# A change to a kernel

A Trainium2 kernel in raw Bass. Each change is traced through the code before it is run; then its result is given, and at the end why.

## The inputs

From the reference program:

~~~python
D_MODEL = 1024
BATCH = 1
SEQ = 128
DEPTH = 2
DEC_BATCH = 1
DEC_SEQ = 1024
PAST_LEN = 128
GRID_W = 64
N_MIXERS = 3
N_SC = len(range(0, DEPTH, N_MIXERS))
N_MLA = len(range(1, DEPTH, N_MIXERS))
N_HY = len(range(2, DEPTH, N_MIXERS))
D_FF = 4 * D_MODEL
MOD_CHUNKS = 6
EPS = 1e-6
N_HEADS = 16
QK_NOPE = 64
ROPE_DIM = 32
AXIS_ROPE = ROPE_DIM // 2
QK_DIM = QK_NOPE + ROPE_DIM
V_DIM = 64
Q_RANK = 384
KV_RANK = 256
ROPE_THETA = 10000.0
Q_BLOCK = 128
HY_EMB = 33
HY_BANDS = (HY_EMB - 1) // 2
HY_ORDER = 64
HY_TARGET = 1e-2
HY_FAST = 0.3
HY_SLOW = 1.5
kernel_name = 'hybrid_conv_mla_hyena_diffusion_step'
F32 = jnp.float32
~~~

The reference program's inputs, by name, type and shape:

~~~text
x_prompt: float32 [1, 128, 1024]
x_sample: float32 [1, 1024, 1024]
cache_ckv: float32 [1, 1, 128, 256]
cache_kpe: float32 [1, 1, 128, 32]
c: float32 [1, 1024]
c_ctx: float32 [1024]
norm1_g: float32 [2, 1024]
norm2_g: float32 [2, 1024]
mod_w: float32 [2, 1024, 6144]
mod_b: float32 [2, 6144]
mlp_w1: float32 [2, 1024, 4096]
mlp_w2: float32 [2, 4096, 1024]
sc_w_in: float32 [1, 1024, 3072]
sc_conv_w: float32 [1, 3, 1024]
sc_conv_b: float32 [1, 1024]
sc_w_out: float32 [1, 1024, 1024]
mla_w_dq: float32 [1, 1024, 384]
mla_q_norm_g: float32 [1, 384]
mla_w_uq: float32 [1, 384, 1536]
mla_w_dkv: float32 [1, 1024, 288]
mla_kv_norm_g: float32 [1, 256]
mla_w_ukv: float32 [1, 256, 2048]
mla_qn_g: float32 [1, 96]
mla_kn_g: float32 [1, 96]
mla_w_o: float32 [1, 1024, 1024]
hy_w_in: float32 [0, 1024, 3072]
hy_conv_w: float32 [0, 3, 3072]
hy_conv_b: float32 [0, 3072]
hy_f_w0: float32 [0, 33, 64]
hy_f_b0: float32 [0, 64]
hy_f_w1: float32 [0, 64, 64]
hy_f_b1: float32 [0, 64]
hy_f_w2: float32 [0, 64, 64]
hy_f_b2: float32 [0, 64]
hy_f_w3: float32 [0, 64, 2048]
hy_sin_freq: float32 [0, 64]
hy_bias: float32 [0, 1024]
hy_w_out: float32 [0, 1024, 1024]
~~~

## The kernel

This version passes the check below. Parts that the changes do not touch are left out, as marked.

~~~python
from contextlib import ExitStack
import concourse.bass as bass
from concourse import mybir
from concourse.alu_op_type import AluOpType as ALU
ACT = mybir.ActivationFunctionType
AX_X = mybir.AxisListType.X
F32 = mybir.dt.float32
F32R = mybir.dt.float32r
ds = bass.ds
P = 128
D = 1024
KT = D // P
NS, NP = 1024, 128
N = NS + NP
NT = N // P
TB = 384
BANK = 512
# ... lines 18 to 20 left out
MODS = 6 * KT
# ... lines 22 to 24 left out
HEADS, NOPE, ROPE, QK, VD = 16, 64, 32, 96, 64
QR, KVR = 384, 256
QT, CT = QR // P, KVR // P
KEYS = N + 128
KTILES = KEYS // P
PROMPT_K, CACHE_K = 8, 9
# ... lines 31 to 47 left out
SKEW = 2
QUERY_UNITS = 5
ROWS_FREE = 5
# ... lines 51 to 56 stand in the diff
MLP_BLOCKS = CHUNKS * BLOCKS_CHUNK
B_IN = 0
B_OUT = B_IN + BLOCKS_IN
B_MLP0 = B_OUT + BLOCKS_OUT
B_LAT = B_MLP0 + MLP_BLOCKS
B_ATT = B_LAT + QT + CT + 1
B_WO = B_ATT + 2 * PAIRS
B_MLP1 = B_WO + BLOCKS_OUT
B_END = B_MLP1 + MLP_BLOCKS
VEC = {}
# ... lines 67 to 69 left out
    VEC[_name] = (_row, _row + _rows)
    _row += _rows
VROWS = _row
def block_words(b):
    if B_ATT <= b < B_WO:
        return QT * 2 * QK + CT * 2 * NOPE if (b - B_ATT) % 2 == 0 else CT * 2 * VD
# ... lines 76 to 78 left out
def block_stages(b):
    if B_ATT <= b < B_WO:
        return 0
    for start in (B_MLP0, B_MLP1):
# ... lines 83 to 89 stand in the diff
U_V, U_TURN, U_QK, U_MAX = 3, 6, 8, 1
U_PAIR = U_V + U_TURN + U_QK + U_MAX + U_TURN + U_MAX
U_LEAD = U_QK + U_TURN + U_MAX
def attention_released(b):
    p, odd = divmod(b - B_ATT, 2)
# ... lines 95 to 99 left out
        self.at, self.step, self.i = dict(at), {}, None
# ... lines 101 to 115 left out
def build(nc, T, outs):
    y_t, new_ckv, new_kpe = outs
    with ExitStack() as ctx:
# ... lines 119 to 139 left out
        trig = at("trig", [P, 2, NT, ROPE], F32, cursor[0] - 2 * D * 4)
        kpe_rot = at("kpe_rot", [P, KTILES, ROPE], F32, cursor[0] - 2 * D * 4 + 2 * NT * ROPE * 4)
        sums = at("sums", [P, N], F32, cursor[0] - N * 4)
# ... lines 143 to 148 left out
        rstd = new("rstd", [P, N])
        rot_cos, rot_sin, rot_a, rot_b = (
            at(f"rot{k}", [P, NT, ROPE], F32, cursor[0] - N * 4 + k * NT * ROPE * 4) for k in range(4))
        kpe = new("kpe", [P, KTILES, ROPE])
        kpe_sq = new("kpe_sq", [P, KTILES])
        g_q = new("g_q", [P, QK])
        g_k = new("g_k", [P, QK])
# ... lines 156 to 165 left out
        ql = at("ql", [P, QT, N], F32, G0)
        ckv = at("ckv", [P, CT, KEYS], F32, G0 + QT * N * 4)
# ... lines 168 to 173 left out
        ql_hi = at("ql_hi", [P, QT, N], F32R, H0)
        ql_lo = at("ql_lo", [P, QT, N], F32R, H0 + QT * N * 4)
        ckv_hi = at("ckv_hi", [P, CT, KEYS], F32R, H0 + 2 * QT * N * 4)
        ckv_lo = at("ckv_lo", [P, CT, KEYS], F32R, H0 + 2 * QT * N * 4 + CT * KEYS * 4)
# ... lines 178 to 193 left out
        p32, p_lo, p_hi = [], [], []
# ... lines 195 to 198 left out
        junk = new("junk", [P, KTILES * ROPE])
# ... lines 200 to 203 left out
        ps = nc.alloc_psum_tensor("ps", [P, 8 * BANK], F32)
# ... lines 205 to 217 left out
        def norm_tile(t):
            return ps[:, 6 * BANK + t % 8 * P:6 * BANK + (t % 8 + 1) * P]
# ... lines 220 to 241 left out
        mod_done = sem("mod_done")
# ... lines 243 to 245 left out
        stage_done = sem("stage_done")
        stage_free = sem("stage_free")
# ... lines 248 to 251 left out
        turn_out = sem("turn_out")
# ... lines 253 to 260 left out
        t_done = sem("t_done")
        h_hi_done = sem("h_hi_done")
        h_lo_done = sem("h_lo_done")
        h_free = sem("h_free")
        norm_mm = sem("norm_mm")
        norm_half = sem("norm_half")
        norm_ready = sem("norm_ready")
        hid_squared = sem("hid_squared")
        lat_done = sem("lat_done")
# ... lines 270 to 275 left out
        x_spilled = sem("x_spilled")
        x_back = sem("x_back")
        cache_loaded = sem("cache_loaded")
        new_stored = sem("new_stored")
# ... lines 280 to 296 left out
        sums_used = sem("sums_used")
# ... lines 298 to 302 left out
        def _(sp):
# ... lines 304 to 312 left out
            def load_mod(index):
# ... lines 314 to 316 left out
                if L.i is not None or L.at["m"] >= FIRST_MODS + 2:
                    sp.wait_ge(mod_done, L.count("m", 1))
# ... lines 319 to 349 left out
            sp.dma_start(kpe[:, CACHE_K, :], T["cache_kpe"][0, 0]).then_inc(gains_in, 16)
            sp.dma_start(g_q[:, :], T["mla_qn_g"].to_broadcast([P, QK])).then_inc(gains_in, 16)
            sp.dma_start(g_k[:, :], T["mla_kn_g"].to_broadcast([P, QK])).then_inc(gains_in, 16)
# ... lines 353 to 372 left out
            if LAYERS > 1:
                load(B_LAT)
                load(B_LAT + 1)
                sp.wait_ge(mod_done, 2 * MODS)
                sp.dma_start(trig[:, :, :, :], T["trig"]).then_inc(gains_in, 16)
                sp.wait_ge(stage_done, stages_through(B_LAT - 1))
                sp.dma_start(ckv[:, :, N:KEYS], T["cache_t"]).then_inc(cache_loaded, 16)
# ... lines 380 to 396 left out
            for j in range(KT):
                sp.wait_ge(stage_free, STAGES - KT + j + 1)
# ... lines 399 to 401 left out
        def _(pool):
# ... lines 403 to 405 left out
            pool.memset(ones[:, P // 2:P], 1.0).then_inc(stage_free, 1)
            pool.memset(eps[:, :], EPS).then_inc(stage_free, 1)
# ... lines 408 to 444 left out
            split_pairs(B_LAT // 2)
            if LAYERS > 1:
                split_pairs((B_ATT - B_LAT) // 2)
# ... lines 448 to 454 stand in the diff
                                            (qT_lo[0][QK:QROWS, :], 0.0, p_free),
                                            (qT_lo[1][QK:QROWS, :], 0.0, arena_ready),
                                            (kT_lo[0][QK:QROWS, :], 0.0, o_free), (kT_lo[1][QK:QROWS, :], 0.0, o_free),
# ... lines 458 to 463 left out
                split_lo(block_words(B_ATT))
# ... lines 465 to 482 left out
        def _(act):
# ... lines 484 to 486 left out
            def split_hi(words=WSLOT):
# ... lines 488 to 492 left out
                elif L.i is not None or b >= 2:
                    act.wait_ge(stage_done, L.count("b", 2, stages_through))
                act.activation(w_hi[s][:, 0:words], w_raw[s][:, 0:words], ACT.Copy).then_inc(w_hi_done, 1)
                L.at["b"] += 1
            def square(src, t, width):
                if L.i is not None or L.at["acc"] >= 2:
                    act.wait_ge(acc_done, L.count("acc", 1))
                act.activation(tmp[t][:, 0:N], src, ACT.Square, scale=width ** -0.5).then_inc(sq_done, 1)
                L.at["acc"] += 1
            def rms(out):
                C["rms"] += 1
                act.wait_ge(mean_mm, C["rms"])
                act.activation(root[:, :], mean_ps(L.at["s"]), ACT.Sqrt, bias=eps[:, 0:1]).then_inc(mean_root, 1)
                act.wait_ge(stage_done, L.at["s"] - 1)
                act.activation(cols3(out[:, :]), stage_ps(L.at["s"]), ACT.Copy).then_inc(stage_free, 1)
                L.at["s"] += 1
            def first_norm():
                for j in range(KT):
                    act.wait_ge(t_done, C["t"] + 1)
# ... lines 512 to 517 left out
                for a, z, c in SEGS:
                    ins = act.activation(h_hi[:, j, a:z], x[:, j, a:z], ACT.Identity, scale=gain[:, n, j, c:c + 1])
                ins.then_inc(h_hi_done, 1)
# ... lines 521 to 535 stand in the diff
            def out_blocks(n):
                with act.Fori(0, KT // 2 - 1) as i:
                    L.enter(i, b=2, s=2, acc=2)
# ... lines 539 to 547 left out
                for j in range(KT - 1):
                    act.wait_ge(h_free, C["free"] + j + 1)
# ... lines 550 to 556 left out
            def relu_of_stage():
                act.wait_ge(stage_done, L.count("s", 1))
                act.activation(cols3(tmp[0][:, 0:N]), stage_ps(L.at["s"]), ACT.Relu).then_inc(relu_done, 1)
                L.at["s"] += 1
                act.wait_ge(stage_free, L.count("s"))
            def relu_of_product(k):
                L.at["s"] += 1
                act.wait_ge(stage_free, L.count("s"))
# ... lines 565 to 571 left out
            def whole_high(n, j):
                act.wait_ge(t_done, C["t"] + 1)
# ... lines 574 to 578 left out
            def chunk(split_last=True, first=None, before_norm=None):
                for k in range(2 * HT):
                    if k < HT:
# ... lines 582 to 587 left out
                        act.activation(hid_hi[:, k, :], tmp[1][:, 0:N], ACT.Copy).then_inc(hid_hi_done, 1)
# ... lines 589 to 618 left out
            for j in range(KT):
                if j == 2:
                    act.wait_ge(row_mm, 1)
                    act.activation(cond_row[:, :, :].rearrange("p c n -> p (c n)"), ps[:, 0:2 * D],
                                   ACT.Copy).then_inc(row_out, 1)
# ... lines 624 to 628 left out
            act.wait_ge(mod_done, FIRST_MODS)
            first_norm()
            def in_blocks(last=False):
                for k in range(6):
                    if k % 3 == 0:
                        act.wait_ge(stage_done, L.count("s", 1))
                        act.wait_ge(stage_free, L.count("s"))
                        act.activation(cols3(tmp[0][:, 0:N]), stage_ps(L.at["s"]), ACT.Copy).then_inc(stage_free, 1)
# ... lines 637 to 644 left out
            act.wait_ge(stage_free, L.at["s"] - 3)
            for j in range(KT):
                if j < KT - 1:
                    act.wait_ge(h_free, j + 1)
                else:
                    split_hi()
                    act.wait_ge(stage_free, L.at["s"])
                act.activation(h_hi[:, j, 0:N], v32[:, j, :], ACT.Copy).then_inc(h_hi_done, 1)
# ... lines 653 to 695 stand in the diff
                    A.at["u"] += 1
                def v_unit(k, i):
                    a, z = groups(KTILES, 4)[i]
                    b0 = unit_ps(k)
                    unit_high(v_cols(v_hi, a, z), ps[:, b0:b0 + (z - a) * 2 * VD].rearrange(
                        "p (t h n) -> p t h n", h=2, n=VD))
                def turn_queries(k, s, i):
                    a, z = groups(NT, 4)[i]
# ... lines 704 to 718 left out
                def expanded(k, out, n, shape):
                    b0 = unit_ps(k)
                    rows_ = ps[:, b0:b0 + n]
                    act.wait_ge(unit_done, A.count("u", -1))
                    act.activation(out, shape(rows_), ACT.Copy)
                    act.activation(rows_, rows_, ACT.Square).then_inc(unit_sq, 1)
                    A.at["u"] += 1
                def q_unit(k, i):
                    a, z = groups(NT, 2)[i]
                    expanded(k, q_tok[:, a:z, :, :].rearrange("p t h n -> p (t h n)"), (z - a) * 2 * QK, lambda v: v)
                def k_unit(k, i):
# ... lines 730 to 740 stand in the diff
                        turn_queries(2 * i + 1, 1, i)
                def expand_and_turn(k):
                    for i in range(3):
                        q_unit(k + 2 * i, i)
                        turn_keys(k + 2 * i + 1, 1, i)
                    for i in (3, 4):
                        q_unit(k + 3 + i, i)
# ... lines 748 to 753 left out
                def step(head, j):
# ... lines 755 to 759 left out
                    act.activation(p32[s][:, 0:n], bank(3 + pos % 2, n), ACT.Exp, scale=SCALE).then_inc(p_exp, 1)
                    act.wait_ge(p_exp, A.count("j", -1))
                    act.activation(p_hi[s][:, 0:n], p32[s][:, 0:n], ACT.Copy).then_inc(p_hi_done, 1)
                    A.at["j"] += 1
                def output(head, qb, p):
# ... lines 765 to 773 left out
                    act.activation(sums[to, cols], pv_ps(g, of, n), ACT.Copy).then_inc(o_free, 1)
                def pair(last, p):
                    for pos in range(2 * STEPS):
# ... lines 777 to 794 left out
                        if j == SPLIT_AT and not last:
                            split_hi(block_words(B_ATT + 1) if head == 0 else WSLOT)
                        if pos in (14, STEPS + 9 + LAG):
                            output(head, 0, p)
                        if pos in (STEPS + 6, STEPS + 7):
                            output(0, pos - STEPS - 5, p)
                    output(1, 1, p)
# ... lines 802 to 808 stand in the diff
                split_hi(block_words(B_ATT))
                A.at["u"] += U_MAX
                with act.Fori(0, PAIRS - 1) as p:
# ... lines 812 to 821 left out
        def _(pe):
# ... lines 823 to 836 left out
            def stage(w0, tiles, src, ready=None, free=None, wide=False):
                s, slot = L.at["s"], L.at["b"] % 2
                pe.wait_ge(stage_free, L.count("s", 1))
                for k in range(tiles):
# ... lines 841 to 846 left out
                    if free and k < tiles - 1:
                        ins.then_inc(free, 1)
                ins.then_inc(stage_done, 1)
# ... lines 850 to 852 left out
            def skewed_blocks(ready, wide=False):
                for k in range(KT + SKEW):
# ... lines 855 to 860 left out
                    for n in range(2):
# ... lines 862 to 865 left out
                        if t == 0:
                            weights(n)
                            pe.wait_ge(stage_free, L.count("s", 1 - n))
                        if n == 0:
                            ready(t)
                        ins = three(token_tiles(s, wide), t, t == 0, t == KT - 1,
                                    [w_hi[slot][:, t * P:(t + 1) * P], w_lo[slot][:, t * P:(t + 1) * P]],
                                    [lambda c, h=h: h[:, t, tile_cols(c, wide)] for h in (h_hi, h_lo)])
                        if t == KT - 1:
# ... lines 875 to 882 stand in the diff
                                    start=True, stop=True)
                ins.then_inc(mean_mm, 1)
                C["rms"] += 1
            def norm_broadcast():
                pe.wait_ge(mean_inverse, C["rms"])
                for t in range(NT - 1):
                    ins = pe.matmul(norm_tile(t), root[:, t:t + 1].to_broadcast([P, P]), ident[:, :],
                                    start=True, stop=True)
                ins.then_inc(norm_mm, 1)
            def norm_last():
                C["norm"] += 1
                pe.wait_ge(norm_half, C["norm"])
                pe.matmul(norm_tile(NT - 1), root[:, NT - 1:NT].to_broadcast([P, P]), ident[:, :],
                          start=True, stop=True).then_inc(norm_mm, 1)
            def h_block(ready=None, free=None, wide=False):
                weights()
                stage(lambda k: k * P, KT, (h_hi, h_lo), ready, free, wide)
                L.at["b"] += 1
            def h_ready(base):
                return lambda k: pe.wait_ge(h_lo_done, base + k + 1)
# ... lines 903 to 908 left out
            def cond_rows():
                for c in range(2):
                    for k in range(KT):
                        ins = pe.matmul(ps[:, c * D + k * P:c * D + (k + 1) * P],
# ... lines 913 to 919 stand in the diff
                    ins = pe.transpose(ps[:, b * BANK + k * P:b * BANK + k * P + rows_], src, ident[0:rows_, 0:rows_])
                ins.then_inc(turn_mm, 1)
                C["turn"] += 1
            def sum_squares(n):
                s = L.at["s"]
                C["acc"] += n
                pe.wait_ge(acc_done, C["acc"])
                pe.wait_ge(stage_free, max(s - 1, 2))
                for t in range(NT):
                    ins = pe.matmul(mean_ps(s)[:, t:t + 1], tmp[2][:, t * P:(t + 1) * P], ones[:, 0:1],
                                    start=True, stop=True)
                ins.then_inc(mean_mm, 1)
                C["rms"] += 1
                pe.wait_ge(mean_inverse, C["rms"])
                for t in range(NT):
                    ins = pe.matmul(stage_ps(s)[:, t // 3, t % 3 * P:(t % 3 + 1) * P],
                                    root[:, t:t + 1].to_broadcast([P, P]), ident[:, :], start=True, stop=True)
                ins.then_inc(stage_done, 1)
                L.at["s"] += 1
            def first_down_block():
                weights()
                slot = L.at["b"] % 2
                for half, t in DOWN_ORDER:
                    if t == 0:
                        pe.wait_ge(stage_free, L.count("s", 1 - half))
# ... lines 945 to 951 left out
                    if t == HT - 1:
                        ins.then_inc(stage_done, 1)
# ... lines 954 to 970 left out
            def mlp():
                chunk(h_ready(C["h"]))
                C["h"] += 2 * KT
                pe.wait_ge(h_lo_done, C["h"])
# ... lines 975 to 1000 left out
            def out_blocks():
                skewed_blocks(h_ready(C["h"]))
                with pe.Fori(1, KT // 2 - 1) as i:
                    L.enter(i - 1, b=2, s=2)
                    for k in range(2):
                        h_block()
                    L.leave(KT // 2 - 2)
                h_block()
                h_block(free=h_free)
                C["h"] += KT
# ... lines 1011 to 1031 stand in the diff
                    back = 0 if k == 0 else 2
                    if A.i is not None or A.at["u"] > back:
                        pe.wait_ge(unit_free, A.count("u", back))
                    return unit_ps(k)
# ... lines 1036 to 1038 left out
                def q_unit(k, i):
                    if i == 0:
                        weights()
                    a, z = groups(NT, 2)[i]
                    b0 = unit(k)
                    for t in range(a, z):
                        out = ps[:, b0 + (t - a) * 2 * QK:b0 + (t - a + 1) * 2 * QK]
                        for kt in range(QT):
                            cols = slice(kt * 2 * QK, (kt + 1) * 2 * QK)
                            ins = three([(out, 0)], kt, kt == 0, kt == QT - 1,
# ... lines 1049 to 1057 stand in the diff
                    b0 = unit(k)
                    for t in range(a, z):
                        out = ps[:, b0 + (t - a) * 2 * VD:b0 + (t - a + 1) * 2 * VD].rearrange(
                            "p (h n) -> p h n", h=2)
                        for kt in range(CT):
                            ins = three([(out, 0)], kt, kt == 0, kt == CT - 1,
                                        [r[:, kt, t * P:(t + 1) * P] for r in (ckv_hi, ckv_lo)],
                                        [lambda _, w=w: w[:, w0:w0 + 2 * CT * VD].rearrange(
                                            "p (h k n) -> p h k n", h=2, k=CT)[:, :, kt, :]
# ... lines 1067 to 1148 left out
                def pair(last):
# ... lines 1150 to 1175 left out
                                turn_part(k, pos == TURN_K)
                            if pos == ROWS_A:
                                max_unit(k + U_TURN)
# ... lines 1179 to 1185 stand in the diff
                turn_part(U_QK, True)
                for t in range(NT):
                    max_tile(0, t, t % 2 * 5 * BANK, min(t, 1))
# ... lines 1189 to 1202 left out
        def _(dve):
# ... lines 1204 to 1206 left out
            def own(ins):
                ins.then_inc(dve_self, 1)
                S.at["n"] += 1
                dve.wait_ge(dve_self, S.count("n"))
            def shifts_out():
                dve.wait_ge(mod_mm, KT)
                dve.tensor_tensor(mod[:, 0:KT, :], shift_ps.rearrange("p (k c) -> p k c", c=2),
                                  mod_bias[:, 0:KT].unsqueeze(2).to_broadcast([P, KT, 2]), ALU.add).then_inc(mod_done, KT)
                L.at["m"] += KT
            def first_gain(k):
# ... lines 1217 to 1223 left out
                dve.tensor_scalar(gain[:, 0, k, :], mod_acc[:, slot, :], scale_bias[:, k:k + 1],
                                  vec[:, g0 + k:g0 + k + 1], ALU.add, ALU.mult).then_inc(mod_done, 1)
                L.at["m"] += 1
                dve.wait_ge(mod_done, L.at["m"])
            def first_norm():
                def scaled(k):
                    if C["h"]:
                        dve.wait_ge(h_lo_done, C["h"])
# ... lines 1232 to 1234 left out
                    ins.then_inc(t_done, 1)
# ... lines 1236 to 1242 left out
                dve.wait_ge(stage_free, L.at["s"])
                scaled(0)
                shifts_out()
                for k in range(KT):
# ... lines 1247 to 1249 left out
                    dve.wait_ge(t_done, C["t"] - (1 if k + 1 < KT else 0))
# ... lines 1251 to 1255 left out
                    ins.then_inc(h_lo_done, 1)
            def mod_next(index):
# ... lines 1258 to 1260 left out
                for c, product in enumerate((mod_prod, raw)):
                    ins = dve.tensor_tensor_reduce(product, raw, cond_row[:, c, :], 1.0, 0.0, ALU.mult, ALU.add,
                                                   mod_acc[:, slot, c:c + 1])
                own(ins)
                dve.tensor_scalar(mod[:, ds(index, 1), :].rearrange("p a c -> p (a c)"), mod_acc[:, slot, :],
# ... lines 1266 to 1272 stand in the diff
                C["turn"] += 1
            def no_squares():
                own(dve.memset(tmp[2][:, 0:N], 0.0))
            def add_square(t):
                if L.i is not None or L.at["acc"] >= 1:
                    dve.wait_ge(acc_done, L.count("acc"))
                dve.wait_ge(sq_done, L.count("acc", -1))
                dve.tensor_tensor(tmp[2][:, 0:N], tmp[2][:, 0:N], tmp[t][:, 0:N], ALU.add).then_inc(acc_done, 1)
                L.at["acc"] += 1
            def inverse_root(whole=True):
                C["rms"] += 1
                dve.wait_ge(mean_root, C["rms"])
                dve.reciprocal(root[:, :], root[:, :]).then_inc(mean_inverse, 1)
                L.at["s"] += 1
                if whole:
                    dve.wait_ge(stage_free, L.at["s"])
            def norm_gain(n):
                scale = n // 2 * MODS + (3 * (n % 2) + 1) * KT
                dve.wait_ge(mod_done, scale + KT)
# ... lines 1292 to 1301 left out
            def low_tile(n, j):
# ... lines 1303 to 1307 left out
                ins.then_inc(h_lo_done, 1)
            def norm_inverse():
                C["rms"] += 1
                dve.wait_ge(mean_root, C["rms"])
                dve.reciprocal(root[:, :], root[:, :]).then_inc(mean_inverse, 1)
                C["norm"] += 1
            def low_rows(dst, src, hi, first, end):
                n = src.shape[2]
                for j in range(first, end):
                    C["h"] += 1
                    dve.wait_ge(h_hi_done, C["h"])
                    dve.tensor_tensor(dst[:, j, 0:n], src[:, j, :], hi[:, j, 0:n].bitcast(F32),
                                      ALU.subtract).then_inc(h_lo_done, 1)
            def residual(j, gate):
                dve.wait_ge(stage_done, L.count("s", 1))
                dve.wait_ge(stage_free, L.count("s"))
# ... lines 1324 to 1327 left out
                ins.then_inc(stage_free, 1)
# ... lines 1329 to 1358 left out
            def whole_row(n, j):
                dve.wait_ge(h_lo_done, C["h"])
# ... lines 1361 to 1363 left out
                ins.then_inc(t_done, 1)
                C["t"] += 1
            def whole_low(n, j, behind):
                C["h"] += 1
                dve.wait_ge(t_done, C["t"] - behind)
# ... lines 1369 to 1373 left out
                ins.then_inc(h_lo_done, 1)
# ... lines 1375 to 1381 left out
            def square_of_product(k):
                dve.wait_ge(stage_done, L.count("s", 1))
                dve.wait_ge(norm_ready, C["norm"])
                dve.wait_ge(hid_squared, C["first"] + k)
                dve.tensor_copy(row_shift[:, k % 2, :], shift_row(L.at["s"]))
                dve.tensor_tensor(cols3(tmp[0][:, 0:N]), stage_ps(L.at["s"]), cols3(rstd[:, :]),
                                  ALU.mult).then_inc(stage_free, 1)
                L.at["s"] += 1
            def square_of_stage(k):
                dve.wait_ge(relu_done, L.count("hid", -1))
                if k == 0:
                    dve.wait_ge(stage_free, L.count("s"))
                else:
                    dve.wait_ge(hid_lo_done, L.count("hid"))
                dve.scalar_tensor_tensor(cols3(tmp[1][:, 0:N]), stage_ps(L.at["s"]), 0.0,
                                         cols3(tmp[0][:, 0:N]), ALU.max, ALU.mult).then_inc(stage_free, 1)
                L.at["s"] += 1
                dve.wait_ge(stage_free, L.count("s"))
            def chunk(gate, m0, first=None, before_norm=None):
                for k in range(2 * HT):
# ... lines 1402 to 1413 left out
                    else:
                        for half in range(2):
                            j = (k - HT) * 2 + half
                            if first is not None:
                                dve.wait_ge(t_done, C["t"])
# ... lines 1419 to 1438 left out
            def mlp(layer, mods):
                gate = layer * MODS + 5 * KT
                dve.wait_ge(h_lo_done, C["h"])
# ... lines 1442 to 1468 left out
            dve.wait_ge(h_lo_done, C["h"])
# ... lines 1470 to 1474 left out
            def in_group(i, f, last=False):
                mod_next(i * 6 + (FIRST_MODS + 3 * f))
                L.at["s"] += 1
                dve.wait_ge(stage_done, L.count("s", 1))
                dve.wait_ge(stage_free, L.count("s"))
# ... lines 1480 to 1483 left out
                ins.then_inc(stage_free, 1)
                L.at["s"] += 1
                mod_next(i * 6 + (FIRST_MODS + 3 * f + 1))
                dve.wait_ge(stage_free, L.count("s"))
# ... lines 1488 to 1495 left out
                dve.wait_ge(stage_done, L.count("s", 1))
# ... lines 1497 to 1501 left out
                ins.then_inc(stage_free, 1)
# ... lines 1503 to 1516 left out
            if LAYERS > 1:
                dve.wait_ge(norm_ready, C["norm"])
                def latent_out(j, dst):
                    dve.wait_ge(stage_done, L.at["s"] - 1)
                    if j >= 2:
                        dve.wait_ge(lat_done, j - 1)
                    dve.tensor_copy(row_shift[:, j % 2, :], shift_row(L.at["s"]))
                    dve.tensor_tensor(cols3(dst), stage_ps(L.at["s"]), cols3(rstd[:, :]), ALU.mult).then_inc(stage_free, 1)
                    L.at["s"] += 1
                def sum_latent(n):
                    no_squares()
# ... lines 1528 to 1558 stand in the diff
                for s in range(2):
                    ins = dve.tensor_tensor(halves(rot_sin[:, :, :])[:, :, :, s, :], halves(trig[:, 1, :, :])[:, :, :, s, :],
# ... lines 1561 to 1581 stand in the diff
                    A.at["u"] += 1
                def unit_low(out, in_, hi):
                    A.at["hi"] += 1
                    dve.wait_ge(unit_hi, A.count("hi"))
                    unit_out(dve.tensor_tensor(out, in_, hi.bitcast(F32), ALU.subtract))
                A.at["hi"] = A.at["sq"] = A.at["rot"] = 0
                def v_unit(k, i):
                    a, z = groups(KTILES, 4)[i]
# ... lines 1590 to 1596 left out
                def turn_keys(k, s, i):
# ... lines 1598 to 1600 left out
                    dve.wait_ge(unit_hi, A.count("hi"))
# ... lines 1602 to 1609 left out
                def unit_sums(k, first, rows_, n):
# ... lines 1611 to 1613 left out
                    unit_out(dve.tensor_reduce(ssq[:, first:first + rows_],
                                               ps[:, b0:b0 + rows_ * n].rearrange("p (r n) -> p r n", n=n), AX_X, ALU.add))
                def q_unit(k, i):
                    a, z = groups(NT, 2)[i]
                    unit_sums(k, 2 * a, 2 * (z - a), QK)
                def k_units(k):
                    for i, (a, z) in enumerate(groups(KTILES, 4)):
                        unit_sums(k + i, 2 * NT + 2 * a, 2 * (z - a), NOPE)
                    dve.wait_ge(unit_free, A.count("u"))
# ... lines 1623 to 1631 stand in the diff
                        v_unit(2 * i, i)
                        turn_queries(2 * i + 1, 1, i)
                def expand_and_turn(k, before):
                    for i in range(3):
                        q_unit(k + 2 * i, i)
                        turn_keys(k + 2 * i + 1, 1, i)
                    for i in (3, 4):
                        q_unit(k + 3 + i, i)
                        if i == 3 and before is not None:
# ... lines 1641 to 1669 left out
                def max_out(t, first=0):
                    n = NP if t == NT - 1 else NS + P
                    dve.wait_ge(max_mm, A.count("m", -1))
                    dve.tensor_reduce(row_max[:, t:t + 1], ps[:, first:first + n], AX_X, ALU.max).then_inc(max_free, 1)
# ... lines 1674 to 1693 left out
                def pair(first, last, p, before):
# ... lines 1695 to 1711 left out
                    if not last:
                        turn_units(U_V + U_TURN + U_QK + U_MAX, 0)
                        for t in range(NT):
                            max_out(t)
                        max_rows(U_V + U_TURN + U_QK + U_MAX + U_TURN, 0)
                        for piece in range(2):
# ... lines 1718 to 1727 stand in the diff
                pair(True, False, 0, None)
                with dve.Fori(1, PAIRS - 1) as p:
                    A.enter(p - 1, u=U_PAIR, g=6, m=2 * NT, r=1, hi=U_V + 2 * U_TURN, sq=U_QK, rot=1)
# ... lines 1731 to 1752 left out
def groups(n, size):
    return [(a, min(a + size, n)) for a in range(0, n, size)]
def halves(ap):
    return ap.rearrange("p t (a s d) -> p t a s d", a=2, s=2)
def v_cols(t, a, z):
    return t[:, a:z, :].rearrange("p t (g n) -> p t g n", g=3)[:, :, 0:3:2, :]
def constants():
# ... lines 1760 to 1763 left out
    trig = np.zeros((P, 2, NT, ROPE), np.float32)
# ... lines 1765 to 1806 left out
_OUTS = [((P, KT, N), "float32"), ((P, CT, NP), "float32"), ((1, 1, NP, ROPE), "float32")]
def kernel(**inputs):
# ... lines 1809 to 1819 left out
    for i, (shape, dtype) in enumerate(_OUTS):
        outs.append(nc.dram_tensor(f"out_{i}_dram", shape, mybir.dt.from_np(_np.dtype(dtype)), kind="ExternalOutput").ap())
    build(nc, tensors, outs)
    r = _run(nc, [arrays], core_ids=[0])
    y, ckv, kpe = (r.results[0][f"out_{i}_dram"] for i in range(len(_OUTS)))
    y = _np.ascontiguousarray(y.transpose(2, 1, 0)).reshape(N, D)
    ckv = _np.ascontiguousarray(ckv.transpose(2, 1, 0)).reshape(1, 1, NP, KVR)
    return y[None, NS:], y[None, :NS], ckv, kpe
~~~

## The check

Each version is built for the chip and then run in the instruction-level simulator with its race detector on. The run must end, and the outputs must be finite and agree with the reference within bounds. A version can fail by a data race, a semaphore race, a deadlock, NaN or inf, wrong values, a read of memory that it has not written, or a refusal by the build. The simulator fills memory that was never written with NaN and refuses most reads of bytes that still belong to an earlier tile.

## Change 1, to the kernel above

~~~diff
--- before.py
+++ after.py
@@ -51,6 +51,7 @@
 NC = 2
 HN = N + NC
 MEAN_AT, RMS_AT = 4, 6
+LAT_MEAN_AT, LAT_RMS_AT = 5, 7
 FIRST_SHIFTS, FIRST_GAINS = 3, 2
 DOWN_ORDER = [(0, 0), (0, 1), (0, 2), (1, 0), (1, 1), (0, 3), (1, 2), (1, 3)]
 BLOCKS_IN, BLOCKS_OUT, BLOCKS_CHUNK = 3 * KT, KT, 2 * HT
@@ -83,7 +84,7 @@
         if start <= b < start + MLP_BLOCKS:
             return 1 if (b - start) % BLOCKS_CHUNK < HT else 2
     return 1
-NORM_STAGES = {B_IN: 1, B_LAT + QT + 1: 1, B_ATT: 1}
+NORM_STAGES = {B_IN: 1}
 def stages_through(b):
     return sum(block_stages(k) for k in range(0, b + 1)) + sum(n for k, n in NORM_STAGES.items() if k <= b)
 STAGES = 2 + stages_through(B_END - 1)
@@ -448,7 +449,7 @@
             if LAYERS > 1:
                 split_lo(block_words(B_ATT))
                 split_lo(block_words(B_ATT + 1))
-                pool.wait_ge(h_lo_done, 5 * KT + QT + CT)
+                pool.wait_ge(lat_done, QT + CT + 1)
                 pool.wait_ge(x_spilled, 16)
                 done = {}
                 for part, value, signal in ((v_hi[:, :, VD:2 * VD], 1.0, p_free), (v_lo[:, :, VD:2 * VD], 0.0, p_free),
@@ -521,15 +522,19 @@
             def high_shifts(n):
                 shift = shift_of(n)
                 act.activation(h_hi[:, :, N:HN], mod[:, shift:shift + KT, :], ACT.Copy).then_inc(shift_hi, 1)
-            def norm_roots():
+            def norm_half_out(out):
                 C["rms"] += 1
                 act.wait_ge(mean_mm, C["rms"])
                 act.activation(root[:, :], norm_mean, ACT.Sqrt, bias=eps[:, 0:1]).then_inc(mean_root, 1)
                 C["norm"] += 1
                 act.wait_ge(norm_mm, 2 * C["norm"] - 1)
-                act.activation(rstd[:, 0:NS], ps[:, 6 * BANK:8 * BANK], ACT.Copy).then_inc(norm_half, 1)
+                act.activation(out[:, 0:NS], ps[:, 6 * BANK:8 * BANK], ACT.Copy).then_inc(norm_half, 1)
+            def norm_last_out(out):
                 act.wait_ge(norm_mm, 2 * C["norm"])
-                act.activation(rstd[:, NS:N], norm_tile(NT - 1), ACT.Copy).then_inc(norm_ready, 1)
+                act.activation(out[:, NS:N], norm_tile(NT - 1), ACT.Copy).then_inc(norm_ready, 1)
+            def norm_roots():
+                norm_half_out(rstd)
+                norm_last_out(rstd)
             def stream_square(j, t):
                 act.wait_ge(stage_free, L.count("s"))
                 square(x[:, ds(j, 1), :].rearrange("p a n -> p (a n)"), t, D)
@@ -653,43 +658,45 @@
             out_blocks(1)
             mlp(0)
             if LAYERS > 1:
-                def latent_high(hi, t, n):
+                def latent_high(hi, t, n, free=None):
                     for j in range(n):
+                        if free is not None:
+                            act.wait_ge(h_free, free + j + 1)
                         act.wait_ge(t_done, C["t"] + 1)
                         act.activation(hi[:, j, :], t[:, j, :], ACT.Copy).then_inc(h_hi_done, 1)
                         C["t"] += 1
                 def latent_bias(j, dst):
-                    act.wait_ge(stage_free, first_latent + j + (2 if j > QT else 1))
+                    act.wait_ge(stage_free, first_latent + j + 1)
                     for a, z, c in SEGS:
                         ins = act.activation(dst[:, a:z], dst[:, a:z], ACT.Identity, bias=row_shift[:, j % 2, c:c + 1])
                     ins.then_inc(lat_done, 1)
                     act.wait_ge(lat_done, j + 1)
                 norm_roots()
                 first_latent = L.at["s"]
+                def latent_square(j):
+                    if j < QT:
+                        latent_bias(j, ql[:, j, :])
+                        square(ql[:, j, :], j % 2, QR)
+                    else:
+                        latent_bias(j, ckv[:, j - QT, 0:N])
+                        square(ckv[:, j - QT, 0:N], (j - QT) % 2, KVR)
                 for k in range(QT + CT + 1):
+                    if k > 0:
+                        latent_square(k - 1)
+                    if k == QT:
+                        norm_half_out(sums)
+                    if k == QT + CT:
+                        latent_high(ql_hi, ql, QT, C["free"])
+                        C["free"] += KT - 1
+                        norm_half_out(sums)
                     split_hi(block_words(L.at["b"]))
                     L.at["s"] += 1
                     if k == 0:
                         act.wait_ge(h_lo_done, 5 * KT)
                         act.dma_start(x_dram, x[:, :, :]).then_inc(x_spilled, 16)
-                    if 1 <= k <= QT:
-                        latent_bias(k - 1, ql[:, k - 1, :])
-                        square(ql[:, k - 1, :], (k - 1) % 2, QR)
                     if k == QT:
-                        rms(sums)
-                    if k == QT + CT - 1:
-                        for j in range(CT):
-                            latent_bias(QT + j, ckv[:, j, 0:N])
-                            square(ckv[:, j, 0:N], j % 2, KVR)
+                        norm_last_out(sums)
                 latent_bias(QT + CT, kpe_t[:, :])
-                act.wait_ge(stage_done, L.at["s"] - 2)
-                latent_high(ql_hi, ql, QT)
-                rms(sums)
-                act.wait_ge(cache_loaded, 16)
-                latent_high(ckv_hi, ckv, CT)
-                act.dma_start(new_ckv, ckv[:, :, NS:N]).then_inc(new_stored, 16)
-                act.wait_ge(turn_out, len(groups(NT, 4)))
-                act.dma_start(new_kpe[0, 0], kpe[:, PROMPT_K, :]).then_inc(new_stored, 16)
                 def unit_high(out, in_):
                     act.wait_ge(unit_done, A.count("u", -1))
                     act.activation(out, in_, ACT.Copy).then_inc(unit_hi, 1)
@@ -730,11 +737,20 @@
                     a, z = groups(KTILES, 4)[i]
                     expanded(k, k_tok[:, a:z, :, 0:NOPE], (z - a) * 2 * NOPE,
                              lambda v: v.rearrange("p (t h n) -> p t h n", h=2, n=NOPE))
-                def qk_units(k):
-                    for i in range(5):
+                def first_units(k):
+                    q_unit(k, 0)
+                    norm_last_out(sums)
+                    act.wait_ge(cache_loaded, 16)
+                    for i in (1, 2):
+                        q_unit(k + i, i)
+                        latent_high(ckv_hi[:, i - 1:i, :], ckv[:, i - 1:i, :], 1)
+                    act.dma_start(new_ckv, ckv[:, :, NS:N]).then_inc(new_stored, 16)
+                    for i in (3, 4):
                         q_unit(k + i, i)
                     for i in range(3):
                         k_unit(k + 5 + i, i)
+                    act.wait_ge(turn_out, len(groups(NT, 4)))
+                    act.dma_start(new_kpe[0, 0], kpe[:, PROMPT_K, :]).then_inc(new_stored, 16)
                 def value_and_turn():
                     for i in range(3):
                         v_unit(2 * i, i)
@@ -802,7 +818,7 @@
                     output(1, 2, p)
                     A.at["p"] += 1
                 act.wait_ge(x_spilled, 16)
-                qk_units(0)
+                first_units(0)
                 token_rstd()
                 turn_part(U_QK, False)
                 turn_part(U_QK, True)
@@ -875,8 +891,8 @@
                             ins.then_inc(stage_done, 1)
                 L.at["s"] += 2
                 L.at["b"] += 2
-            def norm_means():
-                C["acc"] += KT
+            def norm_means(n=KT):
+                C["acc"] += n
                 pe.wait_ge(acc_done, C["acc"])
                 for t in range(NT):
                     ins = pe.matmul(norm_mean[:, t:t + 1], tmp[2][:, t * P:(t + 1) * P], ones[:, 0:1],
@@ -913,7 +929,7 @@
                                         cond[:, k, c:c + 1].to_broadcast([P, P]), ident[:, :], start=True, stop=True)
                 ins.then_inc(row_mm, 1)
             def turn(pieces, out_free):
-                b = 6 + C["turn"] % 2
+                b = 7 - C["turn"] % 2
                 if out_free > 0:
                     pe.wait_ge(turn_out, out_free)
                 for k, (src, rows_) in enumerate(pieces):
@@ -1011,21 +1027,35 @@
             out_blocks()
             mlp()
             if LAYERS > 1:
+                def norm_inside(n):
+                    def at_tile(k):
+                        if k == LAT_MEAN_AT:
+                            norm_means(n)
+                        if k == LAT_RMS_AT:
+                            norm_broadcast()
+                    return at_tile
+                def last_first(k):
+                    if k == 0:
+                        norm_last()
                 skewed_blocks(h_ready(C["h"]), True)
-                for k in range(2, QT + 1):
+                for k in range(2, QT):
                     h_block(wide=True)
-                sum_squares(QT)
-                for k in range(QT + 1, QT + CT):
+                h_block(norm_inside(QT), wide=True)
+                h_block(last_first, wide=True)
+                for k in range(QT + 2, QT + CT):
                     h_block(wide=True)
-                h_block(wide=True)
+                h_block(norm_inside(CT), h_free, True)
                 C["h"] += KT
-                sum_squares(CT)
-                pe.wait_ge(mod_done, 2 * MODS)
-                pe.wait_ge(lat_done, QT + CT + 1)
-                for a, z in groups(NT, 4):
+                def turn_rotary(i):
+                    a, z = groups(NT, 4)[i]
+                    if i == 0:
+                        pe.wait_ge(mod_done, 2 * MODS)
+                        pe.wait_ge(lat_done, QT + CT + 1)
+                    if i == 1:
+                        pe.wait_ge(norm_ready, C["norm"])
                     turn([(kpe_t[:, t * P:(t + 1) * P], P) for t in range(a, z)], C["turn"] - 1)
                 A = Place(j=0, u=0, g=0, m=0, tok=0)
-                C["h"] += QT + CT
+                C["h"] += QT
                 pe.wait_ge(h_lo_done, C["h"])
                 pe.wait_ge(stage_free, L.at["s"])
                 def unit(k):
@@ -1049,9 +1079,15 @@
                                         [r[:, kt, t * P:(t + 1) * P] for r in (ql_hi, ql_lo)],
                                         [lambda _, w=w: w[:, cols] for w in (w_hi[0], w_lo[0])])
                     unit_end(ins)
-                def qk_units(k):
+                def first_units(k):
                     for i in range(5):
                         q_unit(k + i, i)
+                        if i == 0:
+                            norm_last()
+                        elif i < 4:
+                            turn_rotary(i - 1)
+                    C["h"] += CT
+                    pe.wait_ge(h_lo_done, C["h"])
                     kv_units(k + 5, 0, QT * 2 * QK)
                 def kv_unit(k, slot, w0, i):
                     a, z = groups(KTILES, 4)[i]
@@ -1179,7 +1215,7 @@
                     if not last:
                         for pos in range(LAG - 1):
                             scores(pos, pos)
-                qk_units(0)
+                first_units(0)
                 A.at["tok"] += 1
                 pe.wait_ge(arena_ready, 2)
                 turn_part(U_QK, False)
@@ -1266,7 +1302,7 @@
                                   mod_bias[:, ds(index, 1)], None, ALU.add).then_inc(mod_done, 1)
                 L.at["m"] += 1
             def turn_out_(outs):
-                b = 6 + C["turn"] % 2
+                b = 7 - C["turn"] % 2
                 dve.wait_ge(turn_mm, C["turn"] + 1)
                 ins = outs(b * BANK)
                 ins.then_inc(turn_out, 1)
@@ -1528,31 +1564,34 @@
                     for j in range(n):
                         add_square(j % 2)
                 def latent_norm(t, n, g0):
-                    inverse_root()
+                    dve.wait_ge(norm_ready, C["norm"])
                     for j in range(n):
                         dve.scalar_tensor_tensor(t[:, j, 0:N], t[:, j, 0:N], vec[:, g0 + j:g0 + j + 1], sums[:, :],
                                                  ALU.mult, ALU.mult).then_inc(t_done, 1)
                         C["t"] += 1
                 for j in range(QT):
                     latent_out(j, ql[:, j, :])
-                sum_latent(QT)
+                    if j == 0:
+                        no_squares()
+                    if j > 0:
+                        add_square((j - 1) % 2)
+                add_square((QT - 1) % 2)
+                norm_inverse()
                 latent_out(QT, ckv[:, 0, 0:N])
                 latent_norm(ql, QT, VEC["q_norm_g"][0])
                 for j in range(1, CT):
                     latent_out(QT + j, ckv[:, j, 0:N])
-                sum_latent(CT)
+                no_squares()
+                for j in range(CT):
+                    add_square(j % 2)
+                dve.wait_ge(t_done, C["t"])
+                for j in range(QT):
+                    dve.wait_ge(h_free, 2 * (KT - 1) + QT + 1 + j)
+                    low_rows(ql_lo, ql, ql_hi, j, j + 1)
+                norm_inverse()
                 latent_out(QT + CT, kpe_t[:, :])
-                dve.wait_ge(t_done, C["t"])
-                low_rows(ql_lo, ql, ql_hi, 0, QT)
-                latent_norm(ckv, CT, VEC["kv_norm_g"][0])
-                dve.wait_ge(t_done, C["t"])
-                dve.wait_ge(cache_loaded, 16)
-                low_rows(ckv_lo, ckv, ckv_hi, 0, CT)
-                for a, z in groups(NT, 4):
-                    turn_out_(lambda b: dve.tensor_copy(kpe[:, a:z, :], ps[:, b:b + (z - a) * P].rearrange(
-                        "p (k n) -> p k n", k=z - a)[:, :, P - ROPE:P]))
                 dve.wait_ge(gains_in, 16 * 4)
-                dve.wait_ge(turn_out, C["turn"])
+                dve.wait_ge(stage_free, L.at["s"])
                 def gains(g, tiles):
                     return g[:, NOPE:QK].unsqueeze(1).to_broadcast([P, tiles, ROPE])
                 dve.tensor_tensor(rot_cos[:, :, :], trig[:, 0, :, :], gains(g_q, NT), ALU.mult)
@@ -1561,21 +1600,26 @@
                                             halves(gains(g_q, NT))[:, :, :, 1 - s, :], ALU.mult)
                 dve.tensor_tensor(g_col[:, :], vec[:, VEC["qn_col"][0]:VEC["qn_col"][1]],
                                   vec[:, VEC["kn_col"][0]:VEC["kn_col"][1]], ALU.mult)
-                own(dve.tensor_tensor(kpe_rot[:, :, :], kpe[:, :, :], gains(g_k, KTILES), ALU.mult))
-                dve.tensor_tensor(rot_a[:, :, :], kpe_rot[:, 0:NT, :], trig[:, 0, :, :], ALU.mult)
-                for s in range(2):
-                    ins = dve.tensor_tensor(halves(rot_b[:, :, :])[:, :, :, s, :],
-                                            halves(kpe_rot[:, 0:NT, :])[:, :, :, 1 - s, :],
-                                            halves(trig[:, 1, :, :])[:, :, :, s, :], ALU.mult)
-                own(ins)
-                own(dve.tensor_tensor(kpe_rot[:, 0:NT, :], rot_a[:, :, :], rot_b[:, :, :], ALU.add))
-                dve.wait_ge(x_spilled, 16)
-                for t in range(KTILES):
-                    ins = dve.tensor_tensor_reduce(junk[:, t * ROPE:(t + 1) * ROPE],
-                                                   kpe[:, t, :], kpe[:, t, :], 1.0, 0.0, ALU.mult,
-                                                   ALU.add, kpe_sq[:, t:t + 1])
-                own(ins)
-                dve.wait_ge(new_stored, 32)
+                def rotary_out(i):
+                    a, z = groups(NT, 4)[i]
+                    turn_out_(lambda b: dve.tensor_copy(kpe[:, a:z, :], ps[:, b:b + (z - a) * P].rearrange(
+                        "p (k n) -> p k n", k=z - a)[:, :, P - ROPE:P]))
+                def rotary_keys_ready():
+                    dve.wait_ge(turn_out, C["turn"])
+                    own(dve.tensor_tensor(kpe_rot[:, :, :], kpe[:, :, :], gains(g_k, KTILES), ALU.mult))
+                    dve.tensor_tensor(rot_a[:, :, :], kpe_rot[:, 0:NT, :], trig[:, 0, :, :], ALU.mult)
+                    for s in range(2):
+                        ins = dve.tensor_tensor(halves(rot_b[:, :, :])[:, :, :, s, :],
+                                                halves(kpe_rot[:, 0:NT, :])[:, :, :, 1 - s, :],
+                                                halves(trig[:, 1, :, :])[:, :, :, s, :], ALU.mult)
+                    own(ins)
+                    own(dve.tensor_tensor(kpe_rot[:, 0:NT, :], rot_a[:, :, :], rot_b[:, :, :], ALU.add))
+                    dve.wait_ge(x_spilled, 16)
+                    for t in range(KTILES):
+                        ins = dve.tensor_tensor_reduce(junk[:, t * ROPE:(t + 1) * ROPE],
+                                                       kpe[:, t, :], kpe[:, t, :], 1.0, 0.0, ALU.mult,
+                                                       ALU.add, kpe_sq[:, t:t + 1])
+                    own(ins)
                 A = Place(j=0, u=0, g=0, m=0, r=0)
                 def unit_out(ins):
                     ins.then_inc(unit_free, 1)
@@ -1623,9 +1667,19 @@
                     sk = ssq[:, 2 * NT:].rearrange("p (t h) -> p t h", h=2)
                     dve.tensor_tensor(sk, sk, kpe_sq[:, :].unsqueeze(2).to_broadcast([P, KTILES, 2]),
                                       ALU.add).then_inc(ssq_done, 1)
-                def qk_units(k):
-                    for i in range(5):
+                def first_units(k):
+                    latent_norm(ckv, CT, VEC["kv_norm_g"][0])
+                    q_unit(k, 0)
+                    dve.wait_ge(t_done, C["t"])
+                    dve.wait_ge(cache_loaded, 16)
+                    for i in (1, 2):
                         q_unit(k + i, i)
+                        low_rows(ckv_lo, ckv, ckv_hi, i - 1, i)
+                        rotary_out(i - 1)
+                    q_unit(k + 3, 3)
+                    rotary_out(2)
+                    q_unit(k + 4, 4)
+                    rotary_keys_ready()
                     k_units(k + 5)
                 def value_and_turn():
                     for i in range(3):
@@ -1718,10 +1772,11 @@
                             over_sums(piece, p)
                 for qb in range(3):
                     dve.memset(sums[:, qb * BANK:min((qb + 1) * BANK, N)], 1.0).then_inc(sums_used, 1)
-                qk_units(0)
+                first_units(0)
                 for part in range(7):
                     token_scale(part)
                 turn_units(U_QK, 0)
+                dve.wait_ge(new_stored, 32)
                 for t in range(NT):
                     max_out(t, t % 2 * 5 * BANK)
                 max_rows(U_QK + U_TURN, 0)
~~~

### Trace

1. Hunks in order.
- Constants: LAT_MEAN_AT=5, LAT_RMS_AT=7. `NORM_STAGES` keeps only B_IN.
- Pool: the arena memsets wait `lat_done` 6 instead of `h_lo_done`.
- Scalar: `norm_roots` is split into two halves with a destination (`rstd` or `sums`). The latent loop is reordered, `latent_high` gains `h_free` waits, and `first_units` holds the ckv splits and both output DMAs.
- PE: `norm_means(n)`, turn banks 7,6,7, norms inside latent blocks 3 and 5, `h_free` on block 5, and rotary turns between q units.
- Vector: squares interleaved, `norm_inverse`, ql low parts gated by `h_free`, rotary work moved into `first_units`, and `new_stored` waited on later.

2. Block and stage counts, with QT=3 and CT=2. PE runs skewed blocks 0 and 1, then `range(2, QT)` gives block 2, `norm_inside(QT)` is block 3, `last_first` is block 4, `range(5, 5)` is empty, and the last is block 5. That makes six. `sum_squares`, `rms` and `inverse_root` each advanced L.at["s"]; their replacements do not, on any of the three engines. The two removed NORM_STAGES entries match. `latent_bias` now waits for first_latent+j+1 for every j, correct with no norm stage between.

3. First latent norm: is there a cycle? Vector runs out0, memset, out1, add0, out2 (lat_done 1), add1, add2, then `norm_inverse`. Scalar at k=1..3 does bias and square 0, 1, 2, then `norm_half_out(sums)` waits on mean_mm. PE block 3 at k=5 waits for three adds; these need only stages 0..2. At k=7 the broadcast waits for mean_inverse, which needs mean_root, which Scalar gives before its norm_mm wait. The split of block 3's weights must precede Scalar k=3. Its starting index is in left-out lines, but w_hi must already hold B_ATT at `first_units`, and this loop makes six splits using `block_words(L.at["b"])`; that fits a start at least one block ahead. No cycle appears then.

4. Second half: PE block 4 at k=0 issues `norm_last` after norm_half; Scalar's `norm_last_out(sums)` follows its split. Vector's `latent_norm(ql)` waits on norm_ready before it reads `sums`, after freeing stage 3 with `latent_out(QT)`. Block 5 therefore gets its stage.

5. Second norm. Scalar at k=4 squares ckv0 into tmp[0], which square 2 also used. Its acc wait covers only two adds, so is add2 still reading? `norm_half_out` already waited for mean_mm, which PE issued after three adds; the gap is covered. At k=5 ckv1 goes to tmp[1], read last by add1. Scalar's `latent_high(ql_hi)` needs h_free 15..17, from block 5 tiles 0..2. Vector adds both squares before `low_rows`, so PE passes k=5. The low rows need 14+3+1+j = 18..20, whose last is tile 5, ahead of the broadcast at k=7. Vector then inverts. No wait points backwards.

6. Do those h_free numbers protect h_hi? Taking ql_hi to overlay h_hi from its start (hidden), ql_hi tile j ends at (j+1)*1152 words, inside h tile j of pitch 1154, and needs j+1 frees. ql_lo tile j ends at (4+j)*1152, inside h tile 3+j, and needs 4+j frees: QT+1+j. The base of 14 is the in-block and first out-block events, seven each. The increments ride on matmuls, which the Trainium skill's TensorE page says complete in program order. ckv_hi and ckv_lo are written only after a q unit was waited for, hence after block 5.

7. `sums` reuse: the second `norm_half_out(sums)` follows three t_done waits inside `latent_high`, so Vector's ql scaling has read it. Aliasing: trig takes 576 words and kpe_rot 320, so 896 from cursor-2048; `sums` begins at 2048-1152 = 896. Disjoint, if the cursor is the same. rot_* overlays rstd, still read by `latent_out(QT+CT)`. The added `dve.wait_ge(stage_free, L.at["s"])` holds the rot writes back.

8. PSUM banks 6 and 7. `norm_tile(8)` lands at bank 6 columns 0..127. Turn 0 now uses bank 7, whose reader finished by norm_half, on which `norm_last` waited. Turn 1 uses bank 6 and waits for norm_ready C["norm"]; turn 2 uses bank 7 and waits turn_out 1. Vector's `7 - C["turn"] % 2` agrees. Might units sit in banks 6/7? Before the change unit 1 and unit 2 waited for no turn_out, though turns used 6,7,6. `u > back` gives three rotating regions, shared with max units, while `max_out(t)` defaults to bank 0. This points to banks 0..2; the definition is left out.

9. `first_units` by hand.
- PE: q0, norm_last, q1, turn0, q2, turn1, q3 (unit_free 1), turn2 (turn_out 1), q4 (unit_free 2), then h_lo_done.
- Scalar: q0, norm_last_out, cache wait, q1, high0, q2, high1, DMA, q3, q4, k units.
- Vector: `latent_norm(ckv)` on norm_ready, q0, q1, low0, out0, q2, low1, out1, q3, out2, q4.

Scalar reaches norm_last_out after unit 0, which PE has done, so Vector starts. Turn 2 needs out0, which needs only high0. PE's ckv low wait comes after all turns. No cycle. t_done and h_hi_done advance one per tile on both sides. The new_kpe DMA waits for turn_out 3.

10. Pool's weaker wait: lat_done 6 follows Vector's `latent_out(5)`, after the ql low parts, and implies block 5 finished, so h tails and ql are dead. ckv and kpe_t remain live. If v_hi or qT_lo overlaid ckv[:, :, NS:N], the earlier memsets would have raced the new_ckv DMA too, since they never waited on new_stored. The other ckv columns rest on left-out addresses.

11. The `new_stored` wait moved past `turn_units`. Scalar's q_tok and k_tok writes were already unordered against that DMA. qT and kT writes are newly unordered; memsets of the printed lo rows were already so. Later writes such as p tiles still follow the wait. The addresses are left out, so no fault can be shown.

12. Weighing: waits and counts balance on every engine, and bank reuse is ordered. The riskiest new access is turn 1 writing bank 6, where Scalar reads the last norm tile; `pe.wait_ge(norm_ready, C["norm"])` closes it. A hidden alias of ckv or kpe_t with the arena is the remaining danger and would be a data race. The forecast is a pass.

Verdict before the run: it passes the check (chance of passing: 75 in 100).

### Result

The version failed with a data race.

~~~text
RaceCondition: Single-core race (core 0)
WRITE(sums_60) without proper synchronization with prior op WRITE(sums_60) which is Activation instruction #316, but this WRITE is only synchronized with Activation instructions through #315.
Prior Instruction I-1588 : ACT Activation wait:S[norm_mm]>=7 out=[dt.float32@sums_60_set:[[1152, 128], [1, 1024]]] in=[dt.float32@ps_set+3072:[[4096, 128], [1, 1024]], 0, 1, 0] func=ActivationFunctionType.Copy  update:S[norm_half]++1
Current Instruction I-11076 : DVE Memset out=[dt.float32@sums_60_set:[[1152, 128], [1, 512]]] mode=Const constant=1065353216  update:S[sums_used]++1
~~~

## Trying a fix

The message sets Activation #316, I-1588, against Vector's `Memset`, I-11076, which is ordered only through #315. I-1588 waits for `norm_mm>=7`, so it is the fourth norm's `norm_half_out(sums)`, since 2*4-1 = 7. It writes columns 0 to 1023. The memset writes 1.0 to columns 0 to 511 and is the first of three that stand before Vector's `first_units(0)`. The change put `latent_norm(ckv, ...)`, with its `norm_ready` wait, inside that function. Before the change the norm was finished above the memsets; now they can overtake Scalar's copies and destroy factors that `ckv` still needs. A repair can put all three memsets behind both Scalar copies and Vector's reads. After `first_units(0)`, its waits on `norm_ready` and on `t_done` supply both orders. A bare `norm_ready` wait above would still destroy the factors.

~~~diff
--- before.py
+++ after.py
@@ -1771,7 +1771,7 @@
                         for piece in range(2):
                             over_sums(piece, p)
+                first_units(0)
                 for qb in range(3):
                     dve.memset(sums[:, qb * BANK:min((qb + 1) * BANK, N)], 1.0).then_inc(sums_used, 1)
-                first_units(0)
                 for part in range(7):
                     token_scale(part)
~~~

Vector now waits for the whole fourth norm and for the scaled `ckv` before it writes 1.0, so both the write race and the lost factors go. The three `sums_used` increments keep their count but come later. Their waiters are likely the attention outputs, after the first units, so a deadlock is unlikely. The main risk is a second fault hidden until now, such as a left-out alias of `ckv` or `kpe_t` with the attention arena. Chance of passing: 77 in 100.

The patched version failed with a data race.

~~~text
RaceCondition: Single-core race (core 0)
WRITE(rot2_69) without proper synchronization with prior op WRITE(rot2_69) which is Pool instruction #168, but this WRITE is only synchronized with Pool instructions through #158.
Prior Instruction I-725 :  PL TensorTensor wait:S[unit_sq]>=5 out=[dt.float32@rot2_69_set:[[288, 128], [1, 288]]] in=[dt.float32@q_tok_104_set+64:[[1728, 128], [192, 9], [1, 32]], dt.float32@rot0_67_set:[[288, 128], [1, 288]]] op=AluOpType.mult 
Current Instruction I-11104 : DVE TensorTensor wait:S[dve_self]>=124 out=[dt.float32@rot2_69_set:[[288, 128], [1, 288]]] in=[dt.float32@kpe_rot_59_set:[[320, 128], [1, 288]], dt.float32@trig_58_set:[[576, 128], [1, 288]]] op=AluOpType.mult 
~~~

### A second try, on top of the first

The `sums` race is gone; the run shows a second fault of the change that it hid. I-725 is Pool #168, which writes `rot2`, that is `rot_a`, after `unit_sq>=5`, the five squared query units. I-11104 is Vector's `rot_a` product in `rotary_keys_ready()`, synchronized only with Pool through #158. The change put that call behind `q_unit(k + 4, 4)`, so Pool may start while Vector still needs the scratch. Formerly Vector finished it before releasing any unit. PE's fifth unit waits for `unit_free` 2, so the key rotation must stand before Vector releases unit 1. Its three turns can run by then: PE issues the last before its fifth unit, after `unit_free` 1 and `turn_out` 1. Moving all three `rotary_out` calls and the rotation there orders `rot_b` as well, without new scratch or semaphores.

~~~diff
--- before.py
+++ after.py
@@ -1673,12 +1673,12 @@
                     dve.wait_ge(t_done, C["t"])
                     dve.wait_ge(cache_loaded, 16)
+                    for i in range(3):
+                        rotary_out(i)
+                    rotary_keys_ready()
                     for i in (1, 2):
                         q_unit(k + i, i)
                         low_rows(ckv_lo, ckv, ckv_hi, i - 1, i)
-                        rotary_out(i - 1)
-                    q_unit(k + 3, 3)
-                    rotary_out(2)
-                    q_unit(k + 4, 4)
-                    rotary_keys_ready()
+                    for i in (3, 4):
+                        q_unit(k + i, i)
                     k_units(k + 5)
                 def value_and_turn():
~~~

Vector's last scratch access now precedes `unit_free` 2, hence PE's fifth unit, Scalar's fifth square and Pool's start. No cycle shows: the fourth unit needs only `unit_free` 1, the third turn needs `turn_out` 1, and neither turns nor Scalar's high parts need `ckv_lo`. Counts are unchanged. What remains is a third hidden fault, in the later `new_stored` wait or in an arena address left out, so the chance stays moderate. Chance of passing: 77 in 100.

The patched version passed the check.

The run confirms both repairs together, though not on a chip; the moved memsets had no passing run alone. The patch cures both races. It gives up the interleaving of rotary turns with `ckv_lo` and holds PE's fifth unit behind the key rotation. The second try's "must stand" is too strict: a wait in Pool for Vector's last use of the scratch, or separate scratch for the key products, would also remove the reported race. That Pool uses `rot_b`, and the exact counts that `A.count` gives, were inferred, since those lines are left out.

## Why change 1 failed

The first rule is from the message and the code: writes of two engines to the same bytes must be ordered, and here no semaphore wait does it. Before the change, `inverse_root()` waited for the `stage_free` that `rms(sums)` incremented. The Trainium skill's overview likewise says engines run in parallel and synchronize only through semaphores. A memset that lands last destroys factors that `ckv` needs, and a copy that lands last destroys the ones; that would hold on a chip too (not run).

The second rule: scratch that two engines share needs one engine's last access ordered before the other's first write.

The trace in hindsight. Step 7 went wrong. It tested `sums` only against the earlier ql scaling ("so Vector's ql scaling has read it") and against address overlap. It never listed the other writer, `dve.memset(sums[:, qb * BANK:min((qb + 1) * BANK, N)], 1.0)`, printed as context directly above `first_units(0)` in the last hunk. For `rot_*` it asked only about the overlap with `rstd`.

Step 9 began Vector's order at "`latent_norm(ckv)` on norm_ready" and so skipped the three memsets before it. It also stopped Vector at q4, without `rotary_keys_ready()`, and listed no Pool. Pool's lines are left out, so the clash over `rot_a` showed only in the second message. The printed lines did show that this work had moved from before the units to behind all five query units.

Step 12's "waits and counts balance on every engine" is therefore false as a safety claim: the counts balance, but no wait orders either pair. Its choice of turn 1 on bank 6 as the riskiest new access, and of a hidden alias as the remaining danger, missed both.

Step 8's hint that units sit in banks 0..2 was also weak: `max_out`'s default and its width of `NS + P` columns place a max tile there, not a unit, and the first max tiles alternate with `t % 2 * 5 * BANK`. The hint did no harm here, since the patched version keeps the same turn banks.

Step 11 is false in part. Before the change Vector waited for `new_stored` before it released any unit, and from its fourth unit on PE waits for `unit_free`. So Scalar's `q_tok` writes from the fourth unit on, and all its `k_tok` writes, were ordered after the DMAs; the change removed that order too. The patched version passes with the later wait, so this was not the fault.

To carry over. When a consumer of a shared buffer is moved into a later helper, list every write of that buffer between the old and new places, initialising memsets included. Check too which wait of a removed helper ordered those writes. Do the same for shared scratch when its user is moved: ask which engine takes it next, and on what signal.
